# A change to a kernel

A Trainium2 kernel in raw Bass. Each change is traced through the code before it is run; then its result is given, and at the end why.

## The inputs

From the reference program:

~~~python
D_MODEL = 1024
BATCH = 1
SEQ = 256
DEPTH = 2
CHUNK = 64
N_META = 16
BLOCK = 128
N_MIXERS = 3
HEAD_DIM = 64
N_HEADS = D_MODEL // HEAD_DIM
N_KV_HEADS = 4
KV_GROUP = N_HEADS // N_KV_HEADS
KV_DIM = N_KV_HEADS * HEAD_DIM
WINDOW = 128
WINDOW_CHUNKS = WINDOW // CHUNK
ROPE_THETA = 10000.0
D_LRU = D_MODEL
LRU_BLOCK = 256
N_LRU_BLOCKS = D_LRU // LRU_BLOCK
CONV_WIDTH = 4
LRU_C = 8.0
D_FF = 2816
RMS_EPS = 1e-6
N_SB = len(range(0, DEPTH, N_MIXERS))
N_SWA = len(range(1, DEPTH, N_MIXERS))
N_LRU = len(range(2, DEPTH, N_MIXERS))
kernel_name = "hybrid_chunk_causal_sb_swa_rglru_macaron"
_drawn_inputs = setup_inputs
def setup_inputs(seed: int = 0) -> dict:
    key = jax.random.key(seed)
    ks = jax.random.split(key, 20)
    def nrm(k, shape, fan_in):
        return jax.random.normal(k, shape, jnp.float32) * fan_in ** -0.5
    u = jax.random.uniform(ks[18], (N_LRU, D_LRU), jnp.float32, minval=0.9, maxval=0.999)
    a_base = u ** (1.0 / LRU_C)
    lru_lambda = jnp.log(a_base) - jnp.log1p(-a_base)
    return {
        "x": jax.random.normal(ks[0], (BATCH, SEQ, D_MODEL), jnp.float32),
        "meta_tokens": jax.random.normal(ks[1], (N_META, D_MODEL), jnp.float32),
        "norm_g": 1.0 + 0.05 * jax.random.normal(ks[2], (DEPTH, 6, D_MODEL), jnp.float32),
        "ffn_w_gate": nrm(ks[3], (DEPTH, 2, D_MODEL, D_FF), D_MODEL),
        "ffn_w_up": nrm(ks[4], (DEPTH, 2, D_MODEL, D_FF), D_MODEL),
        "ffn_w_down": nrm(ks[5], (DEPTH, 2, D_FF, D_MODEL), D_FF),
        "sb_w_in": nrm(ks[6], (N_SB, D_MODEL, 3 * D_MODEL), D_MODEL),
        "sb_w_out": nrm(ks[7], (N_SB, D_MODEL, D_MODEL), D_MODEL),
        "swa_w_in": nrm(ks[8], (N_SWA, D_MODEL, D_MODEL + 2 * KV_DIM), D_MODEL),
        "swa_sinks": 0.5 * jax.random.normal(ks[9], (N_SWA, N_HEADS), jnp.float32),
        "swa_w_out": nrm(ks[10], (N_SWA, D_MODEL, D_MODEL), D_MODEL),
        "lru_w_in": nrm(ks[11], (N_LRU, D_MODEL, 2 * D_LRU), D_MODEL),
        "lru_conv_w": nrm(ks[12], (N_LRU, CONV_WIDTH, D_LRU), CONV_WIDTH),
        "lru_conv_b": 0.01 * jax.random.normal(ks[13], (N_LRU, D_LRU), jnp.float32),
        "lru_w_a": nrm(ks[14], (N_LRU, N_LRU_BLOCKS, LRU_BLOCK, LRU_BLOCK), LRU_BLOCK),
        "lru_b_a": 0.01 * jax.random.normal(ks[15], (N_LRU, D_LRU), jnp.float32),
        "lru_w_x": nrm(ks[16], (N_LRU, N_LRU_BLOCKS, LRU_BLOCK, LRU_BLOCK), LRU_BLOCK),
        "lru_b_x": 0.01 * jax.random.normal(ks[17], (N_LRU, D_LRU), jnp.float32),
        "lru_lambda": lru_lambda,
        "lru_w_out": nrm(ks[19], (N_LRU, D_LRU, D_MODEL), D_LRU),
    }
def setup_inputs(seed=0):
    import zlib
    import numpy as np
    out = dict(_drawn_inputs(seed))
    spreads = {}
    factors = {'swa_sinks': 8.0}
    for name, (base, spread) in spreads.items():
        noise = np.random.default_rng([zlib.crc32(name.encode()), seed]).standard_normal(out[name].shape)
        drawn = base * np.exp(spread * noise) if base else spread * noise
        out[name] = __import__('jax').numpy.asarray(drawn.astype(out[name].dtype))
    for name, factor in factors.items():
        out[name] = (out[name] * factor).astype(out[name].dtype)
    return out
~~~

## The kernel

This version passes the check below. Parts that the changes do not touch are left out, as marked.

~~~python
from contextlib import ExitStack
import numpy as np
import concourse.bass as bass
from concourse import mybir
P = 128
D = 1024
KT = D // P
SEQ = 256
META = 16
L = META + SEQ
DEPTH = 2
FF = 2816
# ... lines 13 to 19 left out
SCALE = HD ** -0.5
HIDDEN = -1e30
PW = 2048
RAW_SLOTS = 2
SLOTS = 4
# ... lines 25 to 36 left out
Z_BANK, C_BANK, O_BANK = 2, 4, 6
# ... lines 38 to 66 left out
class Sub:
    def __init__(self, u, kind, g0, n_in, n_out, t_in, t_out):
        self.u, self.kind, self.g0, self.n_in, self.n_out = u, kind, g0, n_in, n_out
        self.layer, self.part = u // 3, u % 3
        self.pre = (self.layer * 6 + 2 * self.part) * KT
        self.post = self.pre + KT
        self.t_in, self.t_out = t_in, t_out
        self.factor = 1.0 if self.part == 1 else 0.5
        self.g_out = g0 + n_in
        self.end = g0 + n_in + n_out
def plan():
    subs, g = [], 0
    for u, (kind, n_in, n_out) in enumerate([("ffn", 22, 11), ("sb", 12, 4), ("ffn", 22, 11),
                                             ("ffn", 22, 11), ("swa", 6, 4), ("ffn", 22, 11)]):
        subs.append(Sub(u, kind, g, n_in, n_out, META if u == 5 else 0, META if u >= 4 else 0))
        g += n_in + n_out
    return subs, g
SUBS, PANELS = plan()
BANK_IN = [(0, 1), (2, 3), (4, 5), (6, 7)]
# ... lines 86 to 93 stand in the diff
        return ps[:, bank, 256 * half:256 * half + 256]
    return ps[:, bank_out(t)[d], t.t_out:L]
def out_pair(ps, t, n):
    if t.kind == "swa" and n < 3:
        return ps[:, SW_OUT[2 * n][0], :].rearrange("p (a n) -> p a n", a=2)
    if t.kind == "swa":
# ... lines 100 to 109 stand in the diff
WARM = 10
def build(nc, x_in, gains_in, sinks_in, row_in, panels_in, const_in, out):
    ctx = ExitStack()
    with ctx:
        def sb(name, shape, dt=F32):
            return ctx.enter_context(nc.sbuf_tensor(name, shape, dt))
        def sem(name):
            return ctx.enter_context(nc.semaphore(name))
        ps = ctx.enter_context(nc.psum_tensor("ps", [P, 8, 512], F32))
        const = sb("const", [P, CONST_W])
        raw = sb("raw", [P, RAW_SLOTS, PW])
        w_hi = sb("w_hi", [P, SLOTS, PW], F32R)
        w_lo = sb("w_lo", [P, SLOTS, PW], F32R)
        xT = sb("xT", [P, KT, L])
        y_hi = sb("y_hi", [P, KT, L], F32R)
        y_lo = sb("y_lo", [P, KT, L], F32R)
        fT = sb("fT", [P, KT, L])
        sq = sb("sq", [P, KT, L])
        gains = sb("gains", [P, DEPTH * 6 * KT])
        sinks = sb("sinks", [P, NH])
        rms_inv = sb("rms_inv", [P, L])
        pre_ms = sb("pre_ms", [P, L])
        pre_ln = sb("pre_ln", [P, L])
# ... lines 133 to 138 stand in the diff
            h_hi = ffn_sb("h_hi", [P, FF // P, L], F32R)
            h_lo = ffn_sb("h_lo", [P, FF // P, L], F32R)
            act = ffn_sb("act", [P, 2, 2, L])
            hid = ffn_sb("hid", [P, 2, 2, L])
            x_tok = ffn_sb("x_tok", [P, 4, 512])
            gain_row = ffn_sb("gain_row", [P, D])
# ... lines 145 to 151 left out
        with ExitStack() as over:
# ... lines 153 to 155 left out
            v_tok = mix_sb("v_tok", [P, 3, D])
# ... lines 157 to 160 left out
        with ExitStack() as over:
# ... lines 162 to 172 left out
            sw_lo = swa_sb("sw_lo", [P, KT, SEQ], F32R)
            neg_sinks = swa_sb("neg_sinks", [P, NH])
            neg = swa_sb("neg", [P, 3, 2, 2])
            tot = swa_sb("tot", [P, 3, 2, 2])
            snk = swa_sb("snk", [P, 3, 2, 2])
# ... lines 178 to 183 stand in the diff
        def raw_part(g, part):
            return early[:, part] if g == FIRST else raw[:, g % RAW_SLOTS, part]
        gf = fT[:].rearrange("p a b -> p (a b)")[:, 0:2048].rearrange("p (a b) -> p a b", a=4)
        squares = sq[:].rearrange("p a b -> p (a b)")[:, 0:2048].rearrange("p (a b) -> p a b", a=4)
        def cst(name, rows=P, a=0, b=None):
            lo, hi = CONST[name]
            return const[0:rows, lo + a:(hi if b is None else lo + b)]
# ... lines 191 to 194 left out
        chunk_landed = [[sem(f"chunk_landed{g}_{j}") for j in range(len(CHUNKS))] for g in range(FIRST)]
# ... lines 196 to 202 left out
        lo_ready = sem("lo_ready")
# ... lines 204 to 209 left out
        f_done = sem("f_done")
        f_sq = sem("f_sq")
        f_saved = sem("f_saved")
        f_saved2 = sem("f_saved2")
        f_acc = sem("f_acc")
        post_sum = sem("post_sum")
        post_log = sem("post_log")
        eps_ready = sem("eps_ready")
# ... lines 218 to 223 stand in the diff
        x_acc = sem("x_acc")
        pre_sum = sem("pre_sum")
        pre_var = sem("pre_var")
        pre_log = sem("pre_log")
        rms_ready = sem("rms_ready")
# ... lines 229 to 297 left out
        def _(sp_eng):
# ... lines 299 to 305 left out
            def load(g, it):
                sp_eng.wait_ge(lo_ready, 2 * (g - RAW_SLOTS + 1) + 4 * it)
# ... lines 308 to 320 left out
        def _(pool):
            nc.gpsimd.memset(post_ln[:], 0.0).then_inc(warm_zero, 1)
# ... lines 323 to 327 left out
            for b, at in enumerate((1, 3, 5, 7, 9)):
# ... lines 329 to 332 left out
                c0 = 0 if b == 0 else META
                nc.gpsimd.tensor_tensor(rot_c[:, b % 2, :, c0:L], qkv[:, row:row + 2, c0:L],
                                        spread(cst("cos"), 2, c0), ALU.mult).then_inc(rc_ready, 1)
                if b == 1:
                    for n, (c, k0, zero) in enumerate(SW_WIN):
# ... lines 338 to 346 left out
        def _(a):
            def hi_half(g, c, it=0):
                if c == 0:
                    a.wait_ge(raw_landed[g % RAW_SLOTS], 16 * (g // RAW_SLOTS) + 32 * it)
                    if g >= SLOTS:
                        a.wait_ge(panel_done, g - SLOTS + 1 + 4 * it)
                part = slice(c * HALF, (c + 1) * HALF)
                nc.scalar.copy(w_hi[:, g % SLOTS, part], raw_part(g, part)).then_inc(hi_ready, 1)
            def conv_hi(g, it=0):
                if g < PANELS:
                    hi_half(g, 0, it)
# ... lines 358 to 365 stand in the diff
                    conv_hi(2)
                for c in range(2):
                    nc.scalar.activation(fT[:, 4 * c:4 * c + 4, t0:L], xT[:, 4 * c:4 * c + 4, t0:L],
                                         ACT.Square).then_inc(x_sq, 1)
                conv_hi(SUBS[b].g0 + 3)
                a.wait_ge(pre_var, b + 1)
                nc.scalar.activation(pre_ln[:, t0:L], pre_ms[:, t0:L], ACT.Ln).then_inc(pre_log, 1)
                a.wait_ge(pre_log, b + 1)
                nc.scalar.activation(rms_inv[:, t0:L], pre_ln[:, t0:L], ACT.Exp, scale=-0.5).then_inc(rms_ready, 1)
                if SUBS[b].kind == "ffn":
                    nc.scalar.preload_act_table_set("silu_and_others")
            def first_hi(g, j):
                a.wait_ge(chunk_landed[g][j], 16)
                part = slice(256 * CHUNKS[j][0], 256 * CHUNKS[j][1])
                cp = nc.scalar.copy(w_hi[:, g, part], raw[:, g, part])
                if j < len(CHUNKS) - 1:
                    cp.then_inc(chunk_hi, 1)
                else:
                    cp.then_inc(hi_ready, 2)
            for j, (k0, k1) in enumerate(CHUNKS):
                a.dma_start(xT[:, k0:k1, :], x_in[:, k0:k1, :]).then_inc(x_landed[j], 16)
                if j == 0:
                    a.dma_start(gains[:], gains_in).then_inc(small_landed, 16)
            nc.scalar.preload_act_table_set("natural_log_exp_and_others")
            for j, (k0, k1) in enumerate(CHUNKS):
# ... lines 391 to 393 left out
                for d in range(k0, k1):
                    nc.scalar.activation(y_hi[:, d, :], xT[:, d, :], ACT.Copy,
                                         scale=gains[:, SUBS[0].pre + d:SUBS[0].pre + d + 1]).then_inc(yh_ready, 1)
# ... lines 397 to 401 left out
            for t in SUBS:
                if t.kind == "ffn":
                    base = pairs_before[t.u]
                    def in_step(i, it):
# ... lines 406 to 411 left out
                        else:
                            a.wait_ge(h_ready, base + j + 1 + 2 * it)
                            nc.scalar.copy(h_hi[:, bass.ds(2 * j + 4 * it, 2), t.t_in:L],
                                           hid[:, j % 2, :, t.t_in:L]).then_inc(hh_ready, 1)
                    steps(a, 22, in_step)
                elif t.kind == "sb":
                    def soft(p):
# ... lines 419 to 424 left out
                        nc.scalar.activation(e[:, r], e[:, r], ACT.Exp, scale=-1.0).then_inc(e_exp, 1)
                        a.wait_ge(e_exp, p + 1)
                        nc.scalar.activation(e[:, r], e[:, r], ACT.Ln, bias=1.0).then_inc(e_ln, 1)
# ... lines 428 to 457 left out
                else:
# ... lines 459 to 484 left out
                    for st in range(SW_SLOTS + 1):
# ... lines 486 to 488 left out
                        if st == 0:
                            a.wait_ge(roped, 1)
                            for half in range(2):
                                a_half = slice(HD * half, HD * half + HD)
                                b_half = slice(HD - HD * half, P - HD * half)
# ... lines 494 to 497 left out
                                nc.scalar.copy(vt[:, 2 * n:2 * n + 2, :],
                                               ps[:, 2 + n, :].rearrange("p (a b) -> p a b", a=2)).then_inc(v_saved_a, 1)
                        if 0 <= st - 2 < PAIRS:
                            exps(st - 2)
                        if 0 <= st - 4 < PAIRS:
# ... lines 503 to 508 stand in the diff
                    for n in range(4):
                        a.wait_ge(x_turned, n + 1)
                        nc.scalar.copy(x_tok[:, n, :], ps[:, X_BANK + n, :]).then_inc(xt_saved, 1)
                        nc.scalar.activation(squares[:, n, :], ps[:, X_BANK + n, :], ACT.Square,
                                             accum_out=x_ms[:, n // 2, n % 2:n % 2 + 1]).then_inc(xt_sq, 1)
                    a.wait_ge(xt_sq, 4)
                    for n in range(4):
                        m = n // 2
                        a.wait_ge(tok_done, n + 1)
                        nc.scalar.activation(squares[:, n, :], ps[:, TOK_BANK + n, :], ACT.Square,
                                             accum_out=f_ms[:, m, n % 2:n % 2 + 1]).then_inc(tok_sq, 1)
                        if n % 2:
                            a.wait_ge(eps_tok_ready, 1)
                            a.wait_ge(tok_sum, m + 1)
                            nc.scalar.activation(ln_tok[:, m:m + 1], f_tot[:, m:m + 1], ACT.Ln,
                                                 scale=t.factor ** -2 / D, bias=eps_tok[:, m:m + 1]).then_inc(tok_log, 1)
                            a.wait_ge(tok_log, m + 1)
                            nc.scalar.activation(post_tok[:, m:m + 1], ln_tok[:, m:m + 1], ACT.Exp,
                                                 scale=-0.5).then_inc(tok_post, 1)
                    break
                k = t.u
# ... lines 530 to 550 stand in the diff
        def _(v):
            def lo_half(g, c, it=0):
                part = slice(c * HALF, (c + 1) * HALF)
                v.wait_ge(hi_ready, 2 * g + c + 1 + 8 * it)
                nc.vector.tensor_tensor(w_lo[:, g % SLOTS, part], raw_part(g, part),
                                        w_hi[:, g % SLOTS, part].bitcast(F32), ALU.subtract).then_inc(lo_ready, 1)
# ... lines 557 to 560 left out
            def y_low(b, d):
                t0 = SUBS[b].t_in
                v.wait_ge(yh_ready, KT * b + d + 1)
                nc.vector.scalar_tensor_tensor(
                    out=y_lo[:, d, t0:L], in0=xT[:, d, t0:L],
                    scalar=gains[:, SUBS[b].pre + d:SUBS[b].pre + d + 1],
                    in1=y_hi[:, d, t0:L].bitcast(F32), op0=ALU.mult, op1=ALU.subtract).then_inc(yl_ready, 1)
            def pre_norm(b):
                t = SUBS[b]
                t0 = t.t_in
                v.wait_ge(x_sq, 2 * b + 2)
                for n, m in enumerate((4, 2, 1)):
                    nc.vector.tensor_tensor(fT[:, 0:m, t0:L], fT[:, 0:m, t0:L], fT[:, m:2 * m, t0:L],
                                            ALU.add).then_inc(x_acc, 1)
# ... lines 575 to 577 left out
                nc.vector.tensor_scalar(pre_ms[:, t0:L], ps[:, BANK_PRE, t0:L], 1.0 / D, EPS,
                                        ALU.mult, ALU.add).then_inc(pre_var, 1)
                v.wait_ge(pre_var, b + 1)
                nc.vector.tensor_scalar(eps_ms[:, t0:L], pre_ms[:, t0:L], EPS, None, ALU.mult).then_inc(eps_ready, 1)
                v.wait_ge(eps_ready, b + 1)
                v.wait_ge(rms_ready, b + 1)
            def first_lo(g, j):
                last = j == len(CHUNKS) - 1
                part = slice(256 * CHUNKS[j][0], 256 * CHUNKS[j][1])
                if last:
                    v.wait_ge(hi_ready, 2 * g + 2)
                else:
                    v.wait_ge(chunk_hi, FIRST * j + g + 1)
                sub = nc.vector.tensor_tensor(w_lo[:, g, part], raw[:, g, part], w_hi[:, g, part].bitcast(F32),
                                              ALU.subtract)
                if last:
                    sub.then_inc(lo_ready, 2)
                else:
                    sub.then_inc(chunk_lo, 1)
            v.wait_ge(small_landed, 16)
            for j, (k0, k1) in enumerate(CHUNKS):
                first_lo(0, j)
                first_lo(1, j)
                v.wait_ge(x_landed[j], 16)
                for d in range(k0, k1):
# ... lines 603 to 608 stand in the diff
                    t0 = t.t_in
                    def in_step(i, it):
                        j = i // 2
                        b0 = BANK_IN[i % 4][0]
                        v.wait_ge(panel_done, t.g0 + i + 1 + 4 * it)
                        if i % 2 == 0:
                            nc.vector.tensor_tensor(act[:, j % 2, :, t0:L], ps[:, b0:b0 + 2, t0:L],
                                                    spread(rms_inv, 2, t0), ALU.mult).then_inc(gate_ready, 1)
                            conv_lo(t.g0 + i + 4, it)
                        else:
                            v.wait_ge(silu_ready, base + j + 1 + 2 * it)
                            nc.vector.tensor_tensor(hid[:, j % 2, :, t0:L], act[:, j % 2, :, t0:L],
                                                    ps[:, b0:b0 + 2, t0:L], ALU.mult).then_inc(h_ready, 1)
                            conv_lo(t.g0 + i + 4, it)
                            v.wait_ge(hh_ready, base + j + 1 + 2 * it)
                            nc.vector.tensor_tensor(h_lo[:, bass.ds(2 * j + 4 * it, 2), t0:L],
                                                    hid[:, j % 2, :, t0:L],
                                                    h_hi[:, bass.ds(2 * j + 4 * it, 2), t0:L].bitcast(F32),
                                                    ALU.subtract).then_inc(hl_ready, 1)
                            v.wait_ge(hl_ready, base + j + 1 + 2 * it)
                    steps(v, 22, in_step)
                if t.kind == "sb":
                    v.wait_ge(const_in_sem, 16)
                    def drain_head(i):
                        b0, r0 = BANK_IN[i][0], KT * i
                        v.wait_ge(panel_done, t.g0 + i + 1)
                        nc.vector.tensor_tensor(qkv[:, r0:r0 + 2, :], ps[:, b0:b0 + 2, 0:L],
                                                spread(rms_inv, 2, 0), ALU.mult).then_inc(tile_drained, 1)
                    def drain_tile(n):
# ... lines 638 to 640 left out
                        else:
                            v.wait_ge(panel_done, t.g0 + i + 1)
                        nc.vector.tensor_tensor(qkv[:, KT * (i % 3) + 2 * (i // 3) + c, :], ps[:, c, 0:L],
                                                rms_inv[:], ALU.mult).then_inc(tile_drained, 1)
                    mask = cst("mask_sb").unsqueeze(1).broadcast_to([P, 2, SB_W])
                    def logits(p):
# ... lines 647 to 649 left out
                        nc.vector.scalar_tensor_tensor(out=z[:, p % 2], in0=ps[:, Z_BANK:Z_BANK + 2, 0:SB_W],
                                                       scalar=SCALE, in1=mask, op0=ALU.mult,
                                                       op1=ALU.add).then_inc(z_ready, 1)
                    def softplus(p):
# ... lines 654 to 656 left out
                        nc.vector.scalar_tensor_tensor(out=sp[:, p % 2, :, SB_PAD:], in0=z[:, p % 2], scalar=0.0,
                                                       in1=e[:, p % 2], op0=ALU.max,
                                                       op1=ALU.add).then_inc(sp_ready, 1)
                    def log_weights(p):
# ... lines 661 to 667 left out
                        nc.vector.tensor_tensor(w[:, r, :, SB_PAD:SB_PAD + 16], z[:, r, :, 0:16], tail,
                                                ALU.subtract).then_inc(d_ready, 1)
                    def o_low(p):
                        v.wait_ge(oh_ready, p + 1)
                        nc.vector.tensor_tensor(o_lo[:, p, :], ps[:, O_BANK + p % 2, 0:L],
                                                o_hi[:, p, :].bitcast(F32), ALU.subtract).then_inc(ol_ready, 1)
# ... lines 674 to 705 left out
                elif t.kind == "swa":
# ... lines 707 to 710 left out
                    def drain_head(i):
                        b0, c0 = BANK_IN[i][0], first_col(t, i)
                        v.wait_ge(panel_done, t.g0 + i + 1)
                        nc.vector.tensor_tensor(qkv[:, 2 * i:2 * i + 2, c0:L], ps[:, b0:b0 + 2, c0:L],
                                                spread(rms_inv, 2, c0), ALU.mult).then_inc(sw_drained, 1)
                    def drain_tile(n):
                        if n % 2 == 0:
                            v.wait_ge(sw_tile, n // 2 + 1)
                        else:
                            v.wait_ge(panel_done, t.g0 + 3 + n // 2 + 1)
                        nc.vector.tensor_tensor(qkv[:, SW_Q + 2 + n, META:L], ps[:, 6 + n % 2, META:L],
                                                rms_inv[:, META:L], ALU.mult).then_inc(sw_drained, 1)
                    def rope(b):
                        c0 = 0 if b == 0 else META
# ... lines 725 to 727 left out
                        nc.vector.tensor_tensor(rot_s[:, :, c0:L], turned, spread(cst("sin"), 2, c0),
                                                ALU.mult).then_inc(rs_ready, 1)
                        v.wait_ge(rs_ready, b + 1)
                        v.wait_ge(rc_ready, b + 1)
                        nc.vector.tensor_tensor(qkv[:, row:row + 2, c0:L], rot_s[:, :, c0:L],
                                                rot_c[:, b % 2, :, c0:L], ALU.add).then_inc(roped, 1)
                        v.wait_ge(roped, b + 1)
                    def logits(p):
                        for half in range(2):
# ... lines 737 to 740 left out
                            for c in range(2):
                                k0, k1 = SW_COL[c], SW_COL[c] + SW_KEYS[c]
                                nc.vector.tensor_tensor_reduce(
                                    out=s[:, p % 3, half, k0:k1], in0=ps[:, half, k0:k1], in1=cst("mask_sw", P, k0, k1),
                                    scale=-SCALE, scalar=neg_sinks[:, h:h + 1], op0=ALU.add, op1=ALU.min,
                                    accum_out=neg[:, p % 3, half, c:c + 1]).then_inc(neg_ready, 1)
                    def normalise(p):
# ... lines 748 to 750 left out
                        nc.vector.tensor_tensor(den[:, q], tot[:, q], snk[:, q], ALU.add).then_inc(den_ready, 1)
# ... lines 752 to 754 left out
                        for half in range(2):
                            for c in range(2):
                                k0, k1 = SW_COL[c], SW_COL[c] + SW_KEYS[c]
                                nc.vector.tensor_scalar(s[:, q, half, k0:k1], s[:, q, half, k0:k1],
                                                        inv[:, q, half, c:c + 1], None, ALU.mult).then_inc(p_ready, 1)
                    def o_low(p):
                        v.wait_ge(oh_ready, 8 + p + 1)
                        nc.vector.tensor_tensor(sw_lo[:, p, :], ps[:, 4, 0:SEQ], sw_hi[:, p, :].bitcast(F32),
                                                ALU.subtract).then_inc(ol_ready, 1)
# ... lines 764 to 766 left out
                    nc.vector.tensor_scalar(neg_sinks[:], sinks[:], -1.0, None, ALU.mult).then_inc(sinks_ready, 1)
# ... lines 768 to 787 left out
                if t.u == 5:
                    def weighted(n):
                        v.wait_ge(tok_sq, n + 1)
                        nc.vector.tensor_tensor(gf[:, n, :], ps[:, TOK_BANK + n, :],
                                                gain_row[:, 512 * (n % 2):512 * (n % 2) + 512],
                                                ALU.mult).then_inc(gf_ready, 1)
                    def total(m):
                        v.wait_ge(tok_sq, 2 * m + 2)
                        nc.vector.tensor_tensor(f_tot[:, m:m + 1], f_ms[:, m, 0:1], f_ms[:, m, 1:2],
                                                ALU.add).then_inc(tok_sum, 1)
                    def result(n):
                        v.wait_ge(tok_post, n // 2 + 1)
                        v.wait_ge(gf_ready, n + 1)
                        nc.vector.scalar_tensor_tensor(out=gf[:, n, :], in0=gf[:, n, :],
                                                       scalar=post_tok[:, n // 2:n // 2 + 1], in1=x_tok[:, n, :],
                                                       op0=ALU.mult, op1=ALU.add).then_inc(res_ready, 1)
                    v.wait_ge(xt_sq, 4)
                    nc.vector.tensor_tensor(x_tot[:], x_ms[:, :, 0], x_ms[:, :, 1], ALU.add).then_inc(xt_sum, 1)
                    v.wait_ge(xt_sum, 1)
                    nc.vector.tensor_scalar(eps_tok[:], x_tot[:], t.factor ** -2 * EPS / D, t.factor ** -2 * EPS * EPS,
                                            ALU.mult, ALU.add).then_inc(eps_tok_ready, 1)
# ... lines 809 to 814 left out
                    weighted(2)
                    result(1)
                    total(1)
                    weighted(3)
                    result(2)
# ... lines 820 to 826 stand in the diff
                if t.kind == "ffn":
                    nc.vector.scalar_tensor_tensor(out=sq[:, 0, t0:L], in0=eps_ms[:, t0:L], scalar=float(KT),
                                                   in1=sq[:, 0, t0:L], op0=ALU.mult, op1=ALU.add).then_inc(f_acc, 1)
                else:
# ... lines 831 to 872 stand in the diff
        @block.tensor
        def _(pe):
            def three(dst, slot, col, yh, yl, first, last, shared=False):
                pc = slice(col, col + P)
                nc.tensor.matmul(dst, w_lo[:, slot, pc], yh, start=first, stop=False, skip_group_check=shared)
                nc.tensor.matmul(dst, w_hi[:, slot, pc], yh, start=False, stop=False, skip_group_check=shared)
                return nc.tensor.matmul(dst, w_hi[:, slot, pc], yl, start=False, stop=last, skip_group_check=shared)
            for t in SUBS:
                t0 = t.t_in
                head = HEAD if t.u else FIRST
                if t.u == 0:
# ... lines 884 to 890 stand in the diff
                                         start=True, stop=True).then_inc(pre_sum, 1)
                    pe.wait_ge(yh_ready, KT * t.u + k + 1)
                    if k < KT - 1:
                        for i in range(head):
                            g = t.g0 + i
                            if t.u == 0:
                                j = [k0 for k0, _ in CHUNKS].index(k) if k in [k0 for k0, _ in CHUNKS] else None
                                if j == len(CHUNKS) - 1:
# ... lines 899 to 928 stand in the diff
                    pe.wait_ge(lo_ready, 2 * g + 2 + 8 * it)
                    if i < 3:
                        pass
                    elif i == 3:
                        pe.wait_ge(pre_var, t.u + 1)
# ... lines 934 to 936 left out
                    for c in range(2):
                        for k in range(KT):
                            mm = three(ps[:, BANK_IN[i % 4][c], t0:L], g % SLOTS, 256 * k + P * c,
                                       y_hi[:, k, t0:L], y_lo[:, k, t0:L], k == 0, k == KT - 1)
                    mm.then_inc(panel_done, 1)
                for i in range(head, 3):
                    in_panel(i, 0)
                if t.u == 0:
                    pe.wait_ge(const_in_sem, 16)
                    pe.wait_ge(x_acc, 3)
                    nc.tensor.matmul(ps[:, BANK_PRE, t0:L], cst("ones"), fT[:, 0, t0:L],
# ... lines 948 to 951 left out
                if t.kind == "sb":
                    def in_tile(n):
                        i, c = 3 + n // 2, n % 2
                        g = t.g0 + i
                        pe.wait_ge(lo_ready, 2 * g + 2)
# ... lines 957 to 982 left out
                    def running_sums(p):
# ... lines 984 to 993 left out
                        for half in range(2):
                            bank, row = C_BANK + half, sp[:, p % 2, half]
# ... lines 996 to 1002 left out
                            mm = nc.tensor.matmul(later[:, 16::9, :], cst("ones"),
                                                  row[:, end - 16:end].unsqueeze(1).broadcast_to([P, 2, 16]),
                                                  start=False, stop=True, skip_group_check=True)
# ... lines 1006 to 1030 left out
                    for st in range(SB_TILES + SB_FILL):
                        if st < SB_TILES:
                            in_tile(st)
                        else:
                            d = st - SB_TILES
                            pe.wait_ge(lo_ready, 2 * (t.g_out + 2) + 2)
# ... lines 1037 to 1055 left out
                elif t.kind == "swa":
                    def in_tile(n):
                        g, c = t.g0 + 3 + n // 2, n % 2
                        pe.wait_ge(lo_ready, 2 * g + 2)
# ... lines 1060 to 1067 left out
                    def rotate(b):
# ... lines 1069 to 1071 left out
                        for c in range(2):
# ... lines 1073 to 1075 left out
                            else:
                                mm = nc.tensor.matmul(ps[:, 5, SEQ * c:SEQ * c + SEQ], cst("rot"),
                                                      qkv[:, SW_Q + 2 * b - 2 + c, META:L], start=True, stop=True,
                                                      skip_group_check=True)
                        mm.then_inc(rot_done, 1)
                    def scores(p):
# ... lines 1082 to 1087 left out
                        for at, tok, n in SW_RUNS:
                            q0 = META if at == 0 else META + P
                            for half in range(2):
                                r = slice(HD * half, HD * half + HD)
                                keys = qkv[r, SW_K + kv // 2] if half == kv % 2 else kx[r, kv // 2]
                                mm = nc.tensor.matmul(ps[:, half, at:at + n], qkv[r, SW_Q + p, q0:q0 + P],
                                                      keys[:, tok:tok + n], start=True, stop=True,
                                                      skip_group_check=True)
# ... lines 1096 to 1129 left out
                    def out_unit(j, n):
                        g = t.g_out + j
                        pe.wait_ge(lo_ready, 2 * g + 2)
# ... lines 1133 to 1139 left out
                        for d in (2 * n, 2 * n + 1):
                            for c in range(2):
                                opens = j == c == 0 and (d % 2 == 0 or n == 3)
                                mm = three(out_tile(ps, t, d), g % SLOTS, D * c + P * d, sw_hi[:, 2 * j + c, :],
                                           sw_lo[:, 2 * j + c, :], opens, j == 3 and c == 1, shared=n < 3)
                            if j == 3:
                                mm.then_inc(f_done, 1)
# ... lines 1147 to 1171 left out
                if t.u == 5:
                    def token_three(n, slot, c, hh, hl, first, last):
                        at = D * c + 512 * (n % 2)
                        dst, cols = ps[:, TOK_BANK + n, :], slice(META + P * (n // 2), META + P * (n // 2) + P)
# ... lines 1176 to 1178 left out
                    def token_panel(i, first=False):
                        g = t.g_out + i
                        pe.wait_ge(lo_ready, 2 * g + 2)
# ... lines 1182 to 1202 left out
                    pe.wait_ge(lo_ready, 2 * g + 2)
                    pe.wait_ge(hl_ready, pairs_before[5] + i + 1)
                    for n in range(4):
                        for c in range(2):
                            mm = token_three(n, g % SLOTS, c, h_hi[:, 2 * i + c, :], h_lo[:, 2 * i + c, :], False, c == 1)
                        mm.then_inc(tok_done, 1)
                    break
                t0 = t.t_out
                def out_panel(i, it, first=False, last=False):
                    g = t.g_out + i
                    pe.wait_ge(lo_ready, 2 * g + 2 + 8 * it)
                    pe.wait_ge(hl_ready, pairs_before[t.u] + i + 1 + 4 * it)
                    for d in range(KT):
                        if first and d % 2 == 0:
                            pe.wait_ge((gate_ready, h_ready)[d // 2 % 2], pairs_before[t.u] + 10 + d // 4)
                        for c in range(2):
                            mm = three(ps[:, bank_out(t)[d], t0:L], g % SLOTS, D * c + P * d,
                                       h_hi[:, 2 * i + c + 8 * it, t0:L], h_lo[:, 2 * i + c + 8 * it, t0:L],
                                       first and c == 0, last and c == 1)
                        if last:
                            mm.then_inc(f_done, 1)
                    if last:
                        post_sums()
                    else:
# ... lines 1227 to 1246 stand in the diff
                        for d in range(SB_FILL, KT):
                            if j == 0 and d >= KT - 2:
                                pe.wait_ge(ol_ready, d + 1)
                            mm = out_column(d, [j], True, False)
                        mm.then_inc(panel_done, 1)
                    pe.wait_ge(lo_ready, 2 * (t.g_out + 3) + 2)
                    for d in range(KT):
                        out_column(d, [3], False, True).then_inc(f_done, 1)
                    post_sums()
                elif t.kind == "swa":
# ... lines 1257 to 1331 left out
~~~

## The check

Each version is built for the chip and then run in the instruction-level simulator with its race detector on. The run must end, and the outputs must be finite and agree with the reference within bounds. A version can fail by a data race, a semaphore race, a deadlock, NaN or inf, wrong values, a read of memory that it has not written, or a refusal by the build. The simulator fills memory that was never written with NaN and refuses most reads of bytes that still belong to an earlier tile. The race detector takes semaphore waits and drains, with what follows from them, as order. Queue order serves between TensorE's matmuls and transposes, except in the row-tile case below; on another engine it does not order a compute instruction's write after an earlier compute instruction's read, whatever the distance. It also counts as data races, when nothing orders them, two engines on one PSUM bank and 32-partition quadrant, reads included; two matmuls from different row tiles of one tiling mode into one bank and quadrant; and two Pool instructions in which different Q7 cores both read or both write the same 16 partitions, the cores being counted from each operand's start partition. A wait on an engine's compute instruction covers its earlier compute instructions. Most reads of SBUF or PSUM bytes last written under another tensor's name are refused, padding included.

## Change 1, to the kernel above

~~~diff
--- before.py
+++ after.py
@@ -86,8 +86,6 @@
 BANK_PRE = 7
 def bank_out(t):
     return [0, 1, 2, 3, 4, 5, 6, 7] if t.kind == "sb" else [4, 5, 6, 7, 0, 1, 2, 3]
-def bank_post(t):
-    return bank_out(t)[2]
 def out_tile(ps, t, d):
     if t.kind == "swa":
         bank, half = SW_OUT[d]
@@ -100,10 +98,15 @@
         return ps[:, 0:2, 0:256]
     b0 = bank_out(t)[2 * n]
     return ps[:, b0:b0 + 2, t.t_out:L]
+def token_halves(t):
+    mid = (t.t_out + L) // 2
+    return (t.t_out, mid), (mid, L)
+X_ORDER = [2, 3, 4, 0, 5, 1, 6, 7]
+def bank_half(t):
+    return (2, 3) if t.kind == "swa" else (bank_out(t)[2], bank_out(t)[1])
 def first_col(t, i):
     return META if t.kind == "swa" and i >= 2 else t.t_in
 HEAD = 3
-IDLE = 4
 TOK_BANK, X_BANK = 4, 0
 CHUNKS = [(0, 1), (1, 2), (2, 4), (4, 6), (6, 8)]
 FIRST = 2
@@ -133,6 +136,7 @@
         eps_ms = sb("eps_ms", [P, L])
         post_ln = sb("post_ln", [P, L])
         post_f = sb("post_f", [P, L])
+        gg = sb("gg", [P, 16])
         with ExitStack() as over:
             def ffn_sb(name, shape, dt=F32):
                 return over.enter_context(nc.sbuf_tensor(name, shape, dt))
@@ -178,6 +182,8 @@
             den = swa_sb("den", [P, 3, 2, 2])
             inv = swa_sb("inv", [P, 3, 2, 2])
         scaled = sq[:, 2:4, :]
+        xg = [pre_ms, pre_ln]
+        fg = [sq[:, 4, :], sq[:, 5, :]]
         e = sq[:].rearrange("p a b -> p (a b)")[:, 0:4 * SB_W].rearrange("p (r a n) -> p r a n", r=2, a=2)
         w = fT[:].rearrange("p a b -> p (a b)").rearrange("p (r a n) -> p r a n", r=2, a=2)
         early = sq[:].rearrange("p a b -> p (a b)")[:, 0:PW]
@@ -218,6 +224,12 @@
         post_ready = sem("post_ready")
         u_ready = sem("u_ready")
         x_ready = sem("x_ready")
+        gg_ready = sem("gg_ready")
+        xg_ready = sem("xg_ready")
+        part_ready = sem("part_ready")
+        first_t = sem("first_t")
+        first_half = sem("first_half")
+        first_y = sem("first_y")
         yh_ready = sem("yh_ready")
         yl_ready = sem("yl_ready")
         x_sq = sem("x_sq")
@@ -358,8 +370,8 @@
                     hi_half(g, 1, it)
             def split_y(b):
                 t0 = SUBS[b].t_in
-                for d in range(KT if b == 0 else 1, KT):
-                    a.wait_ge(x_ready, KT * (b - 1) + d + 1)
+                for d in range(KT if b == 0 else 2, KT):
+                    a.wait_ge(x_ready, KT * (b - 1) + X_ORDER.index(d) + 1)
                     nc.scalar.activation(y_hi[:, d, t0:L], xT[:, d, t0:L], ACT.Copy,
                                          scale=gains[:, SUBS[b].pre + d:SUBS[b].pre + d + 1]).then_inc(yh_ready, 1)
                 if b == 0:
@@ -503,6 +515,11 @@
                             o_high(st - 4)
                 if t.kind == "ffn":
                     nc.scalar.preload_act_table_set("natural_log_exp_and_others")
+                if t.u < 5:
+                    for d in range(2):
+                        nc.scalar.activation(xg[d][:], xT[:, d, :], ACT.Copy,
+                                             scale=gains[:, SUBS[t.u + 1].pre + d:SUBS[t.u + 1].pre + d + 1])\
+                            .then_inc(xg_ready, 1)
                 if t.kind != "swa":
                     steps(a, n_split(t), lambda i, it: conv_hi(t.g_out + i + 4, it))
                 if t.u == 5:
@@ -530,21 +547,26 @@
                 t0 = t.t_out
                 def save_f(n):
                     nc.scalar.copy(fT[:, 2 * n:2 * n + 2, t0:L], out_pair(ps, t, n)).then_inc(f_saved, 1)
-                for n in range(3):
+                for n in range(2):
                     a.wait_ge(f_done, KT * k + 2 * n + 2)
                     nc.scalar.activation(sq[:, 2 * n:2 * n + 2, t0:L], out_pair(ps, t, n), ACT.Square)\
                         .then_inc(f_sq, 1)
-                    if n < 2:
-                        save_f(n)
-                for d in range(6, 8):
-                    a.wait_ge(f_done, KT * k + d + 1)
+                    save_f(n)
+                for d in range(4, 7):
+                    a.wait_ge(f_done, KT * k + (6 if t.kind == "swa" and d == 4 else d + 1))
                     nc.scalar.activation(sq[:, d, t0:L], out_tile(ps, t, d), ACT.Square).then_inc(f_sq, 1)
-                save_f(2)
-                a.wait_ge(post_sum, k + 1)
-                nc.scalar.activation(post_ln[:, t0:L], ps[:, bank_post(t), t0:L], ACT.Ln,
-                                     scale=t.factor ** -2 / D).then_inc(post_log, 1)
-                a.wait_ge(post_log, k + 1)
-                nc.scalar.activation(post_f[:, t0:L], post_ln[:, t0:L], ACT.Exp, scale=-0.5).then_inc(post_ready, 1)
+                    if d == 5:
+                        save_f(2)
+                a.wait_ge(f_done, KT * k + KT)
+                for c0, c1 in token_halves(t):
+                    nc.scalar.activation(sq[:, 7, c0:c1], out_tile(ps, t, 7)[:, c0 - t0:c1 - t0],
+                                         ACT.Square).then_inc(f_sq, 1)
+                for i, (c0, c1) in enumerate(token_halves(t)):
+                    a.wait_ge(post_sum, 2 * k + i + 1)
+                    nc.scalar.activation(post_ln[:, c0:c1], ps[:, bank_half(t)[i], c0:c1], ACT.Ln,
+                                         scale=t.factor ** -2 / D).then_inc(post_log, 1)
+                    a.wait_ge(post_log, 2 * k + i + 1)
+                    nc.scalar.activation(post_f[:, c0:c1], post_ln[:, c0:c1], ACT.Exp, scale=-0.5).then_inc(post_ready, 1)
                 if t.u < 5:
                     split_y(t.u + 1)
         @block.vector
@@ -603,6 +625,11 @@
                     y_low(0, d)
             conv_lo(2)
             pre_norm(0)
+            gains_of = gains[:].rearrange("p (u n) -> p u n", n=2 * KT)
+            post_gains = gains[:, KT:KT + 80].rearrange("p (u n) -> p u n", n=2 * KT)[:, :, 0:2]
+            pre_gains = gains_of[:, 1:6, 0:2]
+            nc.vector.tensor_tensor(gg[:, 0:10].rearrange("p (u n) -> p u n", n=2), post_gains, pre_gains,
+                                    ALU.mult).then_inc(gg_ready, 1)
             for t in SUBS:
                 if t.kind == "ffn":
                     base = pairs_before[t.u]
@@ -820,7 +847,7 @@
                     result(3)
                     break
                 k, t0 = t.u, t.t_out
-                v.wait_ge(f_sq, 5 * k + 2)
+                v.wait_ge(f_sq, 7 * k + 2)
                 nc.vector.tensor_tensor(sq[:, 0:2, t0:L], sq[:, 0:2, t0:L], sq[:, 2:4, t0:L],
                                         ALU.add).then_inc(f_acc, 1)
                 v.wait_ge(f_acc, 4 * k + 1)
@@ -831,42 +858,53 @@
                     nc.vector.tensor_scalar(sq[:, 0, t0:L], sq[:, 0, t0:L], KT * EPS, None,
                                             ALU.add).then_inc(f_acc, 1)
                 v.wait_ge(f_acc, 4 * k + 2)
-                v.wait_ge(f_sq, 5 * k + 3)
+                v.wait_ge(f_sq, 7 * k + 4)
                 nc.vector.tensor_tensor(sq[:, 0:2, t0:L], sq[:, 0:2, t0:L], sq[:, 4:6, t0:L],
                                         ALU.add).then_inc(f_acc, 1)
                 v.wait_ge(f_acc, 4 * k + 3)
                 nc.vector.tensor_tensor(sq[:, 0, t0:L], sq[:, 0, t0:L], sq[:, 1, t0:L], ALU.add).then_inc(f_acc, 1)
                 for d in range(6, 8):
-                    v.wait_ge(f_sq, 5 * k + d - 2)
+                    v.wait_ge(f_sq, 7 * k + (5 if d == 6 else 7))
                     nc.vector.tensor_copy(fT[:, d, t0:L], out_tile(ps, t, d)).then_inc(f_saved2, 1)
-                v.wait_ge(post_ready, k + 1)
+                b, tn = k + 1, SUBS[k + 1].t_in
                 v.wait_ge(f_saved, 3 * k + 3)
+                v.wait_ge(gg_ready, 1)
+                v.wait_ge(xg_ready, 2 * k + 2)
+                for i, (c0, c1) in enumerate(token_halves(t)):
+                    v.wait_ge(post_ready, 2 * k + i + 1)
+                    nc.vector.scalar_tensor_tensor(out=fg[0][:, c0:c1], in0=fT[:, 0, c0:c1], scalar=gg[:, 2 * k:2 * k + 1],
+                                                   in1=post_f[:, c0:c1], op0=ALU.mult, op1=ALU.mult).then_inc(first_t, 1)
+                    v.wait_ge(first_t, 2 * k + i + 1)
+                    c0 = max(c0, tn)
+                    add = nc.vector.tensor_tensor(y_hi[:, 0, c0:c1], fg[0][:, c0:c1], xg[0][:, c0:c1], ALU.add)
+                    add.then_inc(yh_ready if i else first_half, 1)
+                nc.vector.scalar_tensor_tensor(out=fg[1][:, t0:L], in0=fT[:, 1, t0:L], scalar=gg[:, 2 * k + 1:2 * k + 2],
+                                               in1=post_f[:, t0:L], op0=ALU.mult, op1=ALU.mult).then_inc(part_ready, 1)
+                v.wait_ge(part_ready, k + 1)
+                nc.vector.tensor_tensor(y_hi[:, 1, tn:L], fg[1][:, tn:L], xg[1][:, tn:L], ALU.add).then_inc(yh_ready, 1)
+                for d in range(2):
+                    nc.vector.tensor_tensor(fg[d][:, tn:L], fg[d][:, tn:L], xg[d][:, tn:L], ALU.add).then_inc(first_y, 1)
+                    v.wait_ge(first_y, 2 * k + d + 1)
+                    v.wait_ge(yh_ready, KT * b + d + 1)
+                    nc.vector.tensor_tensor(y_lo[:, d, tn:L], fg[d][:, tn:L], y_hi[:, d, tn:L].bitcast(F32),
+                                            ALU.subtract).then_inc(yl_ready, 1)
                 v.wait_ge(f_saved2, 2 * k + 2)
-                def u_of(d):
-                    if d < KT:
-                        if d >= 2:
-                            v.wait_ge(x_ready, KT * k + d - 1)
-                        nc.vector.tensor_tensor(scaled[:, d % 2, t0:L], fT[:, d, t0:L], post_f[:, t0:L],
+                def u_of(i):
+                    if i < KT:
+                        if i >= 2:
+                            v.wait_ge(x_ready, KT * k + i - 1)
+                        nc.vector.tensor_tensor(scaled[:, i % 2, t0:L], fT[:, X_ORDER[i], t0:L], post_f[:, t0:L],
                                                 ALU.mult).then_inc(u_ready, 1)
                 u_of(0)
-                for d in range(KT):
-                    if d > 0:
-                        u_of(d + 1)
-                    v.wait_ge(u_ready, KT * k + d + 1)
-                    nc.vector.scalar_tensor_tensor(out=xT[:, d, t0:L], in0=scaled[:, d % 2, t0:L],
+                for i, d in enumerate(X_ORDER):
+                    u_of(i + 1)
+                    v.wait_ge(u_ready, KT * k + i + 1)
+                    nc.vector.scalar_tensor_tensor(out=xT[:, d, t0:L], in0=scaled[:, i % 2, t0:L],
                                                    scalar=gains[:, t.post + d:t.post + d + 1],
                                                    in1=xT[:, d, t0:L], op0=ALU.mult,
                                                    op1=ALU.add).then_inc(x_ready, 1)
-                    if d == 0:
-                        if t.u < 5:
-                            b = t.u + 1
-                            v.wait_ge(x_ready, KT * (b - 1) + 1)
-                            nc.vector.tensor_scalar(y_hi[:, 0, SUBS[b].t_in:L], xT[:, 0, SUBS[b].t_in:L],
-                                                    gains[:, SUBS[b].pre:SUBS[b].pre + 1], None,
-                                                    ALU.mult).then_inc(yh_ready, 1)
-                        u_of(1)
-                    elif t.u < 5:
-                        y_low(t.u + 1, d - 1)
+                    if i >= 1 and X_ORDER[i - 1] >= 2:
+                        y_low(b, X_ORDER[i - 1])
                 if t.u < 5:
                     y_low(t.u + 1, KT - 1)
                     pre_norm(t.u + 1)
@@ -884,7 +922,38 @@
                     pe.wait_ge(warm_zero, 1)
                     for _ in range(WARM):
                         nc.tensor.matmul(ps[:, BANK_PRE, 0:L], post_ln[:, 0:P], post_ln[:], start=True, stop=True)
-                for k in range(KT):
+                def first_hi(k, a, b, opens):
+                    for i in range(head):
+                        g, c0 = t.g0 + i, max(a, first_col(t, i))
+                        if k == 0:
+                            pe.wait_ge(lo_ready, 2 * g + 1)
+                        for c in range(2):
+                            dst = ps[:, BANK_IN[i][c], c0:b]
+                            pc = slice(256 * k + P * c, 256 * k + P * c + P)
+                            nc.tensor.matmul(dst, w_lo[:, g % SLOTS, pc], y_hi[:, k, c0:b], start=opens, stop=False,
+                                             skip_group_check=True)
+                            nc.tensor.matmul(dst, w_hi[:, g % SLOTS, pc], y_hi[:, k, c0:b], start=False, stop=False,
+                                             skip_group_check=True)
+                def first_lo(k):
+                    pe.wait_ge(yl_ready, KT * t.u + k + 1)
+                    for i in range(head):
+                        g, c0 = t.g0 + i, first_col(t, i)
+                        for c in range(2):
+                            pc = slice(256 * k + P * c, 256 * k + P * c + P)
+                            nc.tensor.matmul(ps[:, BANK_IN[i][c], c0:L], w_hi[:, g % SLOTS, pc], y_lo[:, k, c0:L],
+                                             start=False, stop=False, skip_group_check=True)
+                if t.u:
+                    (a0, a1), (b0, b1) = token_halves(SUBS[t.u - 1])
+                    pe.wait_ge(post_log, 2 * t.u)
+                    pe.wait_ge(first_half, t.u)
+                    first_hi(0, a0, a1, True)
+                    pe.wait_ge(yh_ready, KT * t.u + 1)
+                    first_hi(0, b0, b1, False)
+                    pe.wait_ge(yh_ready, KT * t.u + 2)
+                    first_hi(1, a0, b1, False)
+                    first_lo(0)
+                    first_lo(1)
+                for k in range(2 if t.u else 0, KT):
                     if k == KT - 1 and t.u:
                         pe.wait_ge(x_acc, 3 * t.u + 3)
                         nc.tensor.matmul(ps[:, BANK_PRE, t0:L], cst("ones"), fT[:, 0, t0:L],
@@ -899,30 +968,30 @@
                                     pe.wait_ge(lo_ready, 2 * g + 2)
                                 elif j is not None:
                                     pe.wait_ge(chunk_lo, FIRST * j + g + 1)
-                            elif k in (0, 4):
-                                pe.wait_ge(lo_ready, 2 * g + 1 + k // 4)
+                            elif k == 4:
+                                pe.wait_ge(lo_ready, 2 * g + 2)
                             c0 = first_col(t, i)
                             for c in range(2):
                                 dst = ps[:, BANK_IN[i][c], c0:L]
                                 pc = slice(256 * k + P * c, 256 * k + P * c + P)
                                 nc.tensor.matmul(dst, w_lo[:, g % SLOTS, pc], y_hi[:, k, c0:L],
-                                                 start=(k == 0), stop=False)
+                                                 start=(k == 0), stop=False, skip_group_check=t.u > 0)
                                 nc.tensor.matmul(dst, w_hi[:, g % SLOTS, pc], y_hi[:, k, c0:L],
-                                                 start=False, stop=False)
+                                                 start=False, stop=False, skip_group_check=t.u > 0)
                         pe.wait_ge(yl_ready, KT * t.u + k + 1)
                         for i in range(head):
                             g, c0 = t.g0 + i, first_col(t, i)
                             for c in range(2):
                                 pc = slice(256 * k + P * c, 256 * k + P * c + P)
                                 nc.tensor.matmul(ps[:, BANK_IN[i][c], c0:L], w_hi[:, g % SLOTS, pc],
-                                                 y_lo[:, k, c0:L], start=False, stop=False)
+                                                 y_lo[:, k, c0:L], start=False, stop=False, skip_group_check=t.u > 0)
                     else:
                         pe.wait_ge(yl_ready, KT * t.u + k + 1)
                         for i in range(head):
                             g, c0 = t.g0 + i, first_col(t, i)
                             for c in range(2):
                                 mm = three(ps[:, BANK_IN[i][c], c0:L], g % SLOTS, 256 * k + P * c,
-                                           y_hi[:, k, c0:L], y_lo[:, k, c0:L], False, True)
+                                           y_hi[:, k, c0:L], y_lo[:, k, c0:L], False, True, shared=t.u > 0)
                             mm.then_inc(panel_done, 1)
                 def in_panel(i, it):
                     g = t.g0 + i
@@ -1227,20 +1296,17 @@
                         mm.then_inc(panel_done, 1)
                 def post_sums():
                     pe.wait_ge(f_saved, 3 * t.u + 2)
-                    for d in (6, 7, 0):
-                        if d == 0:
-                            pe.wait_ge(f_acc, 4 * t.u + 4)
-                        else:
-                            pe.wait_ge(f_sq, 5 * t.u + d - 2)
-                        mm = nc.tensor.matmul(ps[:, bank_post(t), t0:L], cst("ones"), sq[:, d, t0:L],
-                                              start=(d == 6), stop=(d == 0))
-                        if d == 6:
+                    for i, (c0, c1) in enumerate(token_halves(t)):
+                        bank = bank_half(t)[i]
+                        pe.wait_ge(f_sq, 7 * t.u + 5)
+                        mm = nc.tensor.matmul(ps[:, bank, c0:c1], cst("ones"), sq[:, 6, c0:c1], start=True, stop=False)
+                        if i == 0:
                             mm.then_inc(panel_done, 1)
-                    mm.then_inc(post_sum, 1)
-                    if t.u < 5:
-                        for _ in range(IDLE):
-                            nc.tensor.matmul(ps[:, 3 if t.kind == "swa" else bank_out(t)[3], t0:L], cst("ones"), sq[:, 0, t0:L],
-                                             start=True, stop=True)
+                        pe.wait_ge(f_acc, 4 * t.u + 4)
+                        nc.tensor.matmul(ps[:, bank, c0:c1], cst("ones"), sq[:, 0, c0:c1], start=False, stop=False)
+                        pe.wait_ge(f_sq, 7 * t.u + 6 + i)
+                        nc.tensor.matmul(ps[:, bank, c0:c1], cst("ones"), sq[:, 7, c0:c1],
+                                         start=False, stop=True).then_inc(post_sum, 1)
                 if t.kind == "sb":
                     pe.wait_ge(d_ready, PAIRS)
                     for j in range(t.n_out - 1):
~~~

### Trace

**1. The hunks in order.**
- `bank_post` and `IDLE` go. `token_halves`, `X_ORDER` and `bank_half` come.
- New tensor `gg` [P,16]; aliases `xg`=`pre_ms`,`pre_ln` and `fg`=`sq` rows 4,5.
- Six new semaphores.
- ScalarE `split_y` starts at d=2 with permuted `x_ready` counts. Two `xg` copies are added. The squares give 7 `f_sq`, and row 7 and the Ln/Exp run per token half.
- VectorE gets `gg`, new `f_sq` counts, direct y_hi/y_lo for d=0,1, and a permuted residual update.
- TensorE gets `first_hi`/`first_lo`, a k loop from 2, a `post_sums` in two banks, and no idle matmuls.

**2. Halves and gains.** L=272. With t_out=0 the halves are (0,136),(136,272); with 16 they are (16,144),(144,272). `SUBS[k+1].t_in` equals t_out for k=0..4, so `max(c0, tn)` changes nothing. Gains are 96 wide with pre at 16u and post at 16u+8. `gains[:, KT:KT+80]` grouped by 16 gives post of u=0..4, and `gains_of[:, 1:6, 0:2]` gives pre of u=1..5. So `gg[2k+d]` is post(k)·pre(k+1), and y = gg·f·post_f + pre·x is algebraically the old y.

**3. Does writing `xg` hit live norm data?** `pre_ms` was last read by VectorE's `eps_ms` op, and VectorE then waits `eps_ready` and `rms_ready`. ScalarE waits on later VectorE products (`h_ready` in the FFN) before the copies. `pre_ln` was read by the Exp behind `rms_ready`, on the same chain. xT was complete at ScalarE's last `split_y` wait: d=7 has index 7, so the count is 8b. In the other direction, VectorE writes xT[0] only after `v.wait_ge(xg_ready, 2 * k + 2)`. The next `pre_norm` write of `pre_ms` follows waits on `first_y`. No hazard here.

**4. `f_sq` counts.** Two pair squares, rows 4,5,6, and two halves of row 7 make 7. VectorE waits +2 (pairs), +4 (rows 4,5), +5 (tile 6), +7 (tile 7). TensorE waits +5 for row 6 and +6+i for row 7's halves. All match. VectorE reads tile 7 only after both half squares, so two engines do not meet in that bank. Tiles 6 and 7 lie in different banks (FFN 2,3; sb 6,7; swa 0,1 by `out_pair`). For swa, d=4 waits `f_done` +6, since tiles 4 and 5 share a bank. Otherwise +5 suffices, as tile 5 has its own bank.

**5. `post_sums` banks.** FFN uses 6 and 5, sb 2 and 1: tiles 2 and 1. Both lie in pairs 0 and 1, and `pe.wait_ge(f_saved, 3 * t.u + 2)` covers their squares and copies. Half 0's Ln reads one bank while TensorE fills the other. Each group opens with start on row 6, adds row 0 after `f_acc` +4, and stops on row 7. Swa uses 2 and 3. `SW_OUT` is left out, so whether pair 2 lies in bank 2 cannot be read. The V copies there (`ps[:, 2 + n, :]`) were finished long before. This remains unproved rather than a finding.

**6. Next input banks.** `first_hi` writes banks 0 to 5. After an FFN, bank 5 is read by the second Ln, and `pe.wait_ge(post_log, 2 * t.u)` requires both Lns of sub u-1. Banks 2,3 hold tiles 6,7 read by VectorE's `f_saved2` copies; these precede the `first_half` increment in VectorE's program, and TensorE waits `first_half` ≥ u. After swa, tiles 6,7 in banks 0,1 are covered the same way.

**7. Does splitting the columns break accumulation?** Half A's `w_lo` matmul has start=True. The Trainium skill's PSUM page says such a matmul clears the bits of the whole 2 KiB bank, and later ones overwrite where a bit is clear. Half B, start=False, therefore overwrites first and then adds. Half A's data is not reopened. For swa i=2, c0=16 in half A and 136 in half B. Every later k≥2 matmul has start=False, and the last covers c0:L with stop. The sums come out whole.

**8. `yh_ready` has two writers.** VectorE adds for d=0 (second half) and d=1; ScalarE adds for d=2..7. ScalarE's first waits `x_ready` 8(b-1)+1, incremented after VectorE waited both of its own. The counts 8b+1..8b+8 therefore have fixed owners. ScalarE's indices for d=2..7 are 0,1,2,4,6,7. `yl_ready` runs 0,1, then i=1:2, 2:3, 3:4, 5:5, 7:6, then 7 after the loop; i=4 and 6 skip rows 0 and 1. It is ascending, as TensorE expects.

**9. VectorE reuse of `fg`.** Queue order does not protect a write after a read. The in-place `first_y` add for d=0 overwrites fg[0], read by both y_hi[0] adds. The wait `part_ready` ≥ k+1 is on a later instruction, so it covers them. The d=1 overwrite follows the `first_y` ≥ 2k+1 wait, which covers the y_hi[1] read. Rows 4,5 were last read by the third `f_acc` op, waited at 4k+3. TensorE reads only rows 6,0,7.

**10. Permuted update.** `u_of(0)` writes sq[2], whose read was waited. At i=0 `u_of(1)` is issued; at i=6 `u_of(7)` first waits `x_ready` 8k+6, the reader of slot 1 at i=5. `u_of(8)` is empty. fT is overwritten by ScalarE squares only after `x_ready` 8b. `f_saved2` is waited before any fT[6:8] read.

**11. Deadlock and weights.** TensorE's wait chain is post_sum → Ln/Exp → `first_half`, and VectorE needs nothing from next-sub matmuls before it. k=0,1 use columns below 512, inside HALF, so `lo_ready` 2g+1 suffices; k=4 waits 2g+2. The idle matmuls took no wait with them. `gg` adds 64 bytes per partition.

**12. Weighing.** No printed line leads to a failure. The riskiest access is the early write of bank 5 by `first_hi`, closed by `post_log` ≥ 2u; the in-place `fg` add is closed by `part_ready` and `first_y`. The left-out `SW_OUT` is the remaining doubt, a possible bank conflict. The forecast is a pass.

Verdict before the run: it passes the check (chance of passing: 80 in 100).

### Result

The version passed the check. It also gave the right result on a Trainium2 chip.

## Why change 1 passed

A near version failed with a data race:

~~~text
PsumBankConflict: PSUM bank conflict (core 0): Activation READ(ps) and the earlier PE WRITE(ps) both use PSUM bank 5, partitions 0-31, and nothing orders them: the earlier instruction is PE instruction #6461 and engine Activation is only synchronized with PE instructions through #6455.
Prior Instruction I-7951 :  PE Matmult out=[dt.float32@ps_set+2816:[[4096, 128], [1, 256]]] in=[dt.float32r@sw_lo_set+1792:[[2048, 128], [1, 256]], dt.float32r@w_hi_set+1664:[[8192, 128], [1, 128]]] start_tensor_calc=False stop_tensor_calc=True tile_size=(128, 128) tile_position=(0, 0)  update:S[f_done]++1
[cut]
~~~

From that version to this one:

~~~diff
--- before.py
+++ after.py
@@ -554,5 +554,5 @@
                     save_f(n)
                 for d in range(4, 7):
-                    a.wait_ge(f_done, KT * k + d + 1)
+                    a.wait_ge(f_done, KT * k + (6 if t.kind == "swa" and d == 4 else d + 1))
                     nc.scalar.activation(sq[:, d, t0:L], out_tile(ps, t, d), ACT.Square).then_inc(f_sq, 1)
                     if d == 5:
~~~

The tightest place is ScalarE's square of swa tile 4. Tiles 4 and 5 share one PSUM bank. The check counts ScalarE and TensorE on one bank and 32-partition quadrant as a data race; the Trainium skill's PSUM page calls it a hardware error even at disjoint columns.

The line that keeps them apart is `a.wait_ge(f_done, KT * k + (6 if t.kind == "swa" and d == 4 else d + 1))`, so tile 5's last matmul ends before tile 4 is read.

The near version waited `KT * k + d + 1`, that is +5 at d=4. Its message fits tile 5. Offset 2816 is 5·512+256, the second half of bank 5. The weight column 1664 is 1024+5·128, so c=1, d=5, and `sw_lo_set+1792` is row 7, so j=3. It increments `f_done`. ScalarE was ordered only through #6455, six matmuls before #6461: one tile's two calls of `three` at j=3. The reader is named only as an Activation READ of bank 5; the one differing line changes only the wait before the swa square of tile 4, and an order that ends at #6455, tile 4's last matmul, is what its +5 gave, so the reader is that square.

Before the change, the pair loop protected this bank: `2 * n + 2` at n=2 is already +6.

The other new orders, such as `post_log` before `first_hi`, hold by their printed waits; versions without them were not run.

The trace in hindsight. Step 4 decided it: swa d=4 waits `f_done` +6 because tiles 4 and 5 share a bank. `SW_OUT` is left out, but the printed `out_pair` takes each swa pair with `n < 3` from one bank, which shows the sharing; the near message now places tile 5 in bank 5. With `out_pair` covering pair 2 in one bank, this also answers step 5's doubt whether pair 2 lies in bank 2: it lies in bank 5, away from banks 2 and 3 used by `bank_half` for swa. The pass adds that the simulator met no other conflict there. Step 12 named the early bank 5 write by `first_hi` as riskiest; the near version broke at the square instead, which step 4 had already covered.

To carry over. When a paired PSUM read is split into single tiles, check whether two tiles share a bank and 32-partition quadrant; unless something else orders the two engines there, the first read must then wait for the last matmul into that bank, not only for its own tile.
